# A change to a kernel

A Trainium2 kernel in raw Bass. Each change is traced through the code before it is run; then its result is given, and at the end why.

## The inputs

From the reference program:

~~~python
D_MODEL = 2048
BATCH = 1
SEQ = 256
DEPTH = 1
D_MIX = D_MODEL
D_POOL = D_MIX // 2
POOL_WINDOWS = (2, 4, 8, 16)
N_POOL_GROUPS = len(POOL_WINDOWS)
POOL_GROUP = D_POOL // N_POOL_GROUPS
D_ATTN = D_MIX - D_POOL
HEAD_DIM = 128
N_HEADS = D_ATTN // HEAD_DIM
IDX_HEADS = 16
IDX_DIM = 64
TOPK_MAX = 256
Q_BLOCK = 128
D_FF = 5632
CONV_WIDTH = 3
EPS = 1e-6
D_IN = D_POOL + 3 * D_ATTN + IDX_HEADS * IDX_DIM + IDX_DIM + IDX_HEADS
MOBA_HEADS = 8
MOBA_HEAD_DIM = 128
MOBA_WIDTH = MOBA_HEADS * MOBA_HEAD_DIM
MOBA_BLOCK = 256
MOBA_TOPK = 3
MOBA_Q_CHUNK = 64
PARTIAL_ROPE_DIM = MOBA_HEAD_DIM // 4
MLA_HEADS = 8
MLA_NOPE_DIM = 128
MLA_ROPE_DIM = 64
MLA_V_DIM = 128
MLA_Q_RANK = 512
MLA_KV_RANK = 256
MLA_WIDTH = MLA_HEADS * MLA_V_DIM
MLA_Q_BLOCK = 128
ROPE_THETA = 500000.0
D_FF_2 = -(-8 * D_MODEL // (3 * 256)) * 256
N_BRANCHES = 2
IN_SIZES = (MOBA_WIDTH, MOBA_WIDTH, MOBA_WIDTH, MLA_Q_RANK, MLA_KV_RANK, MLA_ROPE_DIM, N_BRANCHES * D_MODEL)
def setup_inputs(seed=0):
    out = dict(first_inputs(seed))
    for name, value in second_inputs(seed + 1).items():
        if name != "x":
            out[name + "_2"] = value
    return out
def setup_inputs(seed=0):
    import zlib
    import numpy as np
    out = dict(_drawn_inputs(seed))
    spreads = {}
    factors = {'pool_scale': 4.567,
     'q_norm_g': 8.0,
     'k_norm_g': 8.0,
     'ffn_norm_g': 3.956,
     'conv_b': 7.842,
     'attn_norm_2': 8.0,
     'q_norm_2': 8.0,
     'kv_norm_2': 8.0,
     'ffn_norm_2': 4.745,
     'final_norm_2': 2.813}
    for name, (base, spread) in spreads.items():
        noise = np.random.default_rng([zlib.crc32(name.encode()), seed]).standard_normal(out[name].shape)
        drawn = base * np.exp(spread * noise) if base else spread * noise
        out[name] = jnp.asarray(drawn.astype(out[name].dtype))
    for name, factor in factors.items():
        out[name] = (out[name] * factor).astype(out[name].dtype)
    return out
~~~

## The kernel

This version passes the check below. Parts that the changes do not touch are left out, as marked.

~~~python
import concourse.bass as bass
from concourse import mybir
from contextlib import ExitStack
import math
import numpy as np
F32 = mybir.dt.float32
F32R = mybir.dt.float32r
I32 = mybir.dt.int32
ALU = mybir.AluOpType
ACT = mybir.ActivationFunctionType
AX = mybir.AxisListType
P = 128
S = 256
NT = S // P
D = 2048
KT = D // P
CW = 512
KC = 2
KC_KW = 8
RING = 4
LEAD = 3
DFF = 5632
FT = DFF // P
PAIRS = DFF // CW
HD = 128
NH = 8
TOPK = 64
IDX_HEADS, IDX_DIM = 16, 64
KW = IDX_DIM + IDX_HEADS
WINDOWS = (2, 4, 8, 16)
ROPE_A, ROPE_B = 32, 64
EPS = 1e-6
FMIN = -3.4028234663852886e38
ROPE_THETA = 500000.0
ROUND = 1.5 * 2.0 ** 23
# ... lines 36 to 42 stand in the diff
CT = 2 * DFF // P
def rel_unit(u):
    return (0, 8 * u, 8, P) if u < 2 else (1, 4 * (u - 2), 4, S)
def plan():
    groups, first, at = [], [], {}
    def group(*g):
        first.append(first[-1] + len(groups[-1][3]) if groups else 0)
        groups.append(g)
        return first[-1] + len(g[3])
    def put(n, *step):
        at.setdefault(n, []).append(step)
    whole = list(range(KT // KC))
    def copy_out(n, kind, *dest):
        put(n, "evac", kind, len(groups) - 1, *dest)
        if kind == "stage" and dest[0] in ("q1", "k1"):
            put(n + 1, "headsq", dest[0], len(groups) - 1)
            put(n + 3, "headscale", dest[0], len(groups) - 1)
            put(n + 4, "turn_copy", dest[0], len(groups) - 1)
            put(n + 5, "copy2", *dest)
        elif kind == "stage" and dest[0] in ("qa", "ka"):
            put(n + 1, "rope", "a", len(groups) - 1)
            put(n + 4, "turn_copy", dest[0], len(groups) - 1)
            put(n + 5, "copy2", *dest)
        elif kind == "stage" and dest[0] == "qr":
            put(n + 1, "rope", "b", len(groups) - 1)
            put(n + 4, "turn_copy", dest[0], len(groups) - 1)
            put(n + 5, "copy2", *dest)
        elif kind == "stage":
            put(n + 1, "turn_copy", dest[0], len(groups) - 1)
            put(n + 2, "copy2", *dest)
# ... lines 73 to 81 left out
    def residual(n, g, b, gain):
# ... lines 83 to 86 left out
            put(b + 2, "split_x", n, gain, 0)
            put(b + 3, "split_x", n, gain, 1)
        else:
# ... lines 90 to 114 stand in the diff
                attend(b + 2 - 4 * half, "one", 2 * half); attend(b + 10 - 4 * half, "one", 2 * half + 1)
    for n in range(2):
        b = group("w_in", CW * n, CW, whole, "x")
        put(b, "evac", "stage", len(groups) - 1)
# ... lines 119 to 141 left out
    for name, col in (("qa", 0), ("ka", 1024), ("va", 2048)):
# ... lines 143 to 148 left out
    for name, col in (("qa", 0), ("ka", 1024), ("va", 2048)):
# ... lines 150 to 181 left out
        self.now, self.i, self.per = 0, None, 0
# ... lines 183 to 189 left out
def two_layer_kernel(nc, a, out):
    groups, first, at, up1, up2, n_end = plan()
# ... lines 192 to 196 left out
    with ctx:
        def sb(name, shape, dt=F32, c=ctx):
            return c.enter_context(nc.sbuf_tensor(name, shape, dt))
        def sem(name):
            return ctx.enter_context(nc.semaphore(name))
# ... lines 202 to 204 left out
        xT_hi, xT_lo = xT[:, :, 0], xT[:, :, 1]
        w_raw = sb("w_raw", [P, RING, KC, CW])
        w_hi, w_lo = sb("w_hi", [P, RING, KC, CW], F32R), sb("w_lo", [P, RING, KC, CW], F32R)
        stage = sb("stage", [P, 2, NT, CW])
# ... lines 209 to 212 left out
        cols = sb("cols", [P, G_ROWS + 4 * CT])
# ... lines 214 to 219 left out
        lsum, lmean = sb("lsum", [P, 2, NT]), sb("lmean", [P, 2, NT])
        lrstd = sb("lrstd", [P, 2, NT])
        negmax, psum_, pinv = sb("negmax", [P, 4]), sb("p_sum", [P, 4]), sb("p_inv", [P, 4])
# ... lines 223 to 228 stand in the diff
                v1 = sb("v1", [P, NT, NH * HD], F32, q)
                with ExitStack() as s:
                    qiT = sb("qiT", [P, IDX_HEADS // 2, S], F32, s)
# ... lines 232 to 235 left out
                isc = sb("isc", [P, KEYS], F32, q)
# ... lines 237 to 258 left out
                vb = sb("vb", [P, 2, NT, 2 * HD], F32, q)
                krT = sb("krT", [P, 2, S], F32, q)
                rtmp = sb("rtmp", [P, 2, CW], F32, q)
# ... lines 262 to 268 stand in the diff
        rel = half_a.rearrange("p a b -> p (a b)")
        last = stage[:].rearrange("p g t c -> p g (t c)")
        spare = w_raw[:].rearrange("p r k n -> p r (k n)")
        fgain = halves[:].rearrange("p s a b -> p (s a b)")
        acc = [[ctx.enter_context(nc.psum_tensor(f"acc{g}{t}", [P, CW], F32)) for t in range(NT)] for g in range(2)]
        T = [ctx.enter_context(nc.psum_tensor(f"bank{b}", [P, CW], F32)) for b in range(4)]
# ... lines 275 to 286 stand in the diff
        consts_set, squared, mean_ready, rstd_ready = sem("consts_set"), sem("squared"), sem("mean_ready"), sem("rstd_ready")
        split_full, split_hi, split_lo = sem("split_full"), sem("split_hi"), sem("split_lo")
        copy_full, copy_done = sem("copy_full"), sem("copy_done")
        heads_mean, heads_rstd, heads_scaled, roped = sem("heads_mean"), sem("heads_rstd"), sem("heads_scaled"), sem("roped")
        rel_full, rel_done, isc_added = sem("rel_full"), sem("rel_done"), sem("isc_added")
        scores_full, scores_masked, exp_done, p_ready = sem("scores_full"), sem("scores_masked"), sem("exp_done"), sem("p_ready")
        lat_mean, lat_rstd = sem("lat_mean"), sem("lat_rstd")
        gates_open, mixed, kr_zeroed = sem("gates_open"), sem("mixed"), sem("kr_zeroed")
        spread_full, spread_done, lows_out, joined = sem("spread_full"), sem("spread_done"), sem("lows_out"), sem("joined")
        conv_seeded, conv_done, silu_done = sem("conv_seeded"), sem("conv_done"), sem("silu_done")
        up_banks = [[*acc[par], *((T[2], T[3]) if par == G_UP1 % 2 else (T[0], T[1]))] for par in range(2)]
        hidden, hidden_hi, f_ready = sem("hidden"), sem("hidden_hi"), sem("f_ready")
        dve_step, pool_step, normalised = sem("dve_step"), sem("pool_step"), sem("normalised")
        normalised_act = sem("normalised_act")
        first_tile_done, last_added, last_squared, last_rstd, before_ready, root_ready = (sem(n) for n in (
# ... lines 302 to 326 left out
                c.now, c.i, c.per = start[k] + per[k] * (PAIRS - 1), None, 0
        @block.sync
# ... lines 329 to 337 stand in the diff
                sp.dma_start(w_raw[:, 0, 1], v[:, 1]).then_inc(w_loaded[0], 16)
                chunk.now += 1
            def load(name, col, width, c):
                if chunk.now >= RING:
                    sp.wait_ge(w_split_lo, chunk.value(1 - RING))
                slot = chunk.now % RING
                views = weight_view(name, col, width, c)
                for k, v in enumerate(views):
# ... lines 346 to 352 left out
                    sp.dma_start(d, v).then_inc(w_loaded[slot], 16)
# ... lines 354 to 359 left out
            while g < len(groups):
# ... lines 361 to 363 left out
                elif g == G_UP2:
                    with_loop(sp, {"chunk": chunk}, lambda j: pair(j, "w_gate_2", 0, "w_up_2", 0), {"chunk": 16})
                    g += 2 * PAIRS
# ... lines 367 to 377 stand in the diff
                            load(name, col, width, c)
                        if name == "w_down_2" and col == 0 and c == 16:
                            sp.dma_start(fgain, a["final_norm_2"].rearrange("(a n) -> a n", a=1).to_broadcast([P, D]))\
                              .then_inc(fgain_loaded, 16)
                    g += 1
            def store(t, lo_, hi_):
                sp.dma_start(out[0, t * P:(t + 1) * P, lo_:hi_], x[:, t, lo_:hi_]).then_inc(stored, 16)
            sp.wait_ge(normalised, 1)
            store(0, 0, 2 * CW)
            sp.wait_ge(normalised, 2)
            sp.wait_ge(normalised_act, 1)
            store(0, 2 * CW, D)
            sp.wait_ge(normalised, 3)
            store(1, 0, 2 * CW)
            sp.wait_ge(normalised, 4)
            store(1, 3 * CW, D)
# ... lines 394 to 403 stand in the diff
            pool.dma_start(pos_i[:], a["positions_2"][0, :].rearrange("(t p) -> p t", p=P),
                           allow_slow_non_contiguous=True).then_inc(const_loaded, 16)
            n_rstd, n_heads, n_roped, n_lat, steps = [0], [0], [0], [0], [0]
            def step(ins):
# ... lines 408 to 418 left out
            def on_rstd():
# ... lines 420 to 426 left out
            def on_rope(kind, g):
                pool.wait_ge(acc_taken[g % 2], 2 * (g // 2 + 1))
                pool.wait_ge(tables, 2)
                for t in range(NT):
# ... lines 431 to 444 left out
                    if steps[0]:
                        pool.wait_ge(pool_step, steps[0])
# ... lines 447 to 450 left out
                    pool.wait_ge(pool_step, steps[0])
# ... lines 452 to 461 left out
                pool.wait_ge(pool_step, steps[0])
                pool.sem_inc(roped, 1)
            mine = {"headsq": on_heads, "rstd": on_rstd, "rstd0": on_rstd, "lat_rstd": on_lat, "rope": on_rope}
            for n in range(n_end + 8):
                for step_, *args in at.get(n, []):
                    if step_ == "isc" and args[0] == 5:
                        pool.wait_ge(rel_full, 6)
                        pool.dma_start(pool_w[:], a["pool_w"].rearrange("w (k p) d -> p w k d", p=P)).then_inc(pool_loaded, 16)
# ... lines 470 to 476 left out
                pool.tensor_tensor(last_r[:, t:t + 1], sumsq[:, t, 3:4], minus_half[:, 0:1], ALU.pow).then_inc(last_rstd, 1)
        @block.tensor
# ... lines 479 to 491 stand in the diff
                slot = chunk.now % RING
                for t in range(NT):
                    o = acc[g][t][:, 0:width]
# ... lines 495 to 499 left out
            def last_columns(t, c, par, ends):
                slot = (chunk.now + c) % RING
                kt = (FT // KC - RING + c) * KC
                for k in range(KC):
                    h, l = f_hi[:, kt + k, t * P:(t + 1) * P], f_lo[:, kt + k, t * P:(t + 1) * P]
                    pe.matmul(acc[par][t][:], h, w_hi[:, slot, k], start=False, stop=False)
# ... lines 506 to 525 stand in the diff
                hi, lo = in_slot(w_hi, slot, KW), in_slot(w_lo, slot, KW)
                for k in range(KC_KW):
                    kt = c * KC_KW + k
                    h, l, o = hi[:, k * KW:(k + 1) * KW], lo[:, k * KW:(k + 1) * KW], acc[g][0][0:KW, 0:S]
# ... lines 530 to 533 left out
            def stationary(kind, kt):
# ... lines 535 to 544 left out
                if kind == "cq":
                    return cqT[:, 0, kt], cqT[:, 1, kt]
                return ckvT[:, 0, kt], ckvT[:, 1, kt]
            def stream(g, width, ks, kind, need=None, steps=None, table=True):
                if g is None or g >= 2:
# ... lines 550 to 560 stand in the diff
                        last = columns(c, k, width, stationary(kind, kc * KC + k),
                                       c == 0 and k == 0, c == len(ks) - 1 and k == KC - 1, group.now % 2)
                    if kind == "kw":
                        last = kw_columns(c, group.now % 2)
# ... lines 565 to 570 left out
                if g == len(groups) - 1:
                    for c in range(RING):
                        pe.wait_ge(w_split_lo, chunk.value(c + 1))
                        last = last_columns(0, c, group.now % 2, c == RING - 1)
                    last.then_inc(first_tile_done, 1)
                    for c in range(RING):
# ... lines 577 to 589 stand in the diff
                for t in range(NT):
                    last = turn(0, t * KW, stage[0:KW, g % 2, 0, t * P:(t + 1) * P], KW)
                last.then_inc(kw_turned, 1)
                free[0] = (kw_scaled, NT)
            def turn_ki():
                wait_bank(0)
                turn(0, 0, kdup[:, 0])
                turn(0, P, kdup[:, 1]).then_inc(copy_full, 1)
                copies.now += 1
                free[0] = (copy_done, copies.now)
            def four(bank, pick, done, n):
                for cc in range(2):
                    for t in range(NT):
                        last = turn(bank, cc * S + t * P, pick(cc, t))
                last.then_inc(done, 1)
            def turn_copy(name, g):
                if name in ("q1", "k1"):
                    scaled_n[0] += 1
                    pe.wait_ge(heads_scaled, scaled_n[0])
                elif name in ("qa", "ka", "qr"):
                    roped_n[0] += 1
                    pe.wait_ge(roped, roped_n[0])
# ... lines 612 to 618 left out
            def on_rel(u):
# ... lines 620 to 638 left out
            def on_scores(which, pair):
                wait_bank(2, 3)
                pe.wait_ge(copy_done, copies.now)
                for blk in range(2):
                    nk = P * (blk + 1)
                    for j in range(2):
                        q, k, _ = operands(which, pair, j)
# ... lines 646 to 731 left out
            def on_turn_kr():
                wait_bank(0)
                roped_n[0] += 1
                pe.wait_ge(roped, roped_n[0])
                turn(0, 0, krd[:, 0])
                turn(0, P, krd[:, 1]).then_inc(copy_full, 1)
                copies.now += 1
                free[0] = (copy_done, copies.now)
            def on_turn_kn(k, g):
                wait_bank(0)
                pe.wait_ge(acc_taken[g % 2], 2 * (g // 2 + 1))
# ... lines 743 to 749 stand in the diff
            def run(n):
                for step_, *args in at.get(n, []):
                    if step_ in mine:
                        mine[step_](*args)
            def warm(count):
# ... lines 755 to 776 stand in the diff
                taken_before(par)
                pe.wait_ge(split_lo, splits.value())
                for b in range(2):
                    four(b, lambda cc, t: stage[:, 0, t, (2 * b + cc) * P:(2 * b + cc + 1) * P], split_full, 1)
                splits.now += 2
            def up_turned(par, need, table):
                pe.wait_ge(acc_taken[par], 2 * group.turns(2))
                for c in range(KT // KC):
                    if need and c in need:
                        pe.wait_ge(*need[c])
                    pe.wait_ge(w_split_lo, chunk.value(1))
                    slot = chunk.now % RING
                    for whole in ((True, False) if c % 2 == 0 else (False, True)):
                        for k in range(KC):
                            kt = c * KC + k
# ... lines 792 to 816 left out
            def feed_forward(need):
# ... lines 818 to 824 left out
                counts = {"chunk": chunk, "group": group, "splits": splits}
                with_loop(pe, counts, pair, {"chunk": 16, "group": 2, "splits": 2})
                return {1: lambda: turn_product(1 - par)}
            g, steps = 0, None
# ... lines 829 to 839 stand in the diff
                    need = {c: (f_ready, c // 2 + 1) for c in range(0, FT // KC, 2)}
                elif name == "w_down_2" and col == 0:
                    need = {c: (split_lo, now - 2 * (PAIRS - 1) + c + 1) for c in range(FT // KC)}
                elif name == "w_uq_2" and col == 0:
                    need = {0: (split_lo, lats[0])}
                elif name == "w_ukv_2" and col == 0:
                    need = {0: (split_lo, lats[1])}
                elif name == "w_branch_a_2" and col == 0:
                    need = {0: (split_lo, now)}
# ... lines 849 to 851 left out
                elif g == G_UP2:
                    steps = feed_forward(need)
                    g += 2 * PAIRS
                else:
                    stream(g, width, ks, kind, need, steps)
                    steps = None
# ... lines 858 to 861 left out
        def _(act):
            chunk, loads = Count(), [Count() for _ in range(RING)]
            splits, copies, joins, convs, hiddens = Count(), Count(), Count(), Count(), Count()
            n_rstd, n_squared, n_att, n_rel = [0], [0], [0], [0]
            def split(name, width):
                slot = chunk.now % RING
                loads[slot].now += 2 if name == "w_uq_2" else 1
                act.wait_ge(w_loaded[slot], loads[slot].sixteens())
                if chunk.per or chunk.now >= RING:
                    act.wait_ge(w_used, chunk.value(1 - RING))
                act.activation(in_slot(w_hi, slot, width), in_slot(w_raw, slot, width), ACT.Copy).then_inc(w_split_hi, 1)
                chunk.now += 1
# ... lines 874 to 877 left out
            def on_evac(kind, g, *dest):
                finished(g)
                name, _, width, _, _ = groups[g]
# ... lines 881 to 883 left out
                for t in range(NT):
                    scale = rstd[:, t:t + 1]
                    if name in ("w_uq_2", "w_ukv_2"):
                        k = 0 if name == "w_uq_2" else 1
                        scale = lrstd[:, k, t:t + 1]
# ... lines 889 to 914 left out
            def on_copy2(name, half):
                act.wait_ge(gqk_ready, 1)
                for b in range(2):
                    dest, k = {"qi": (qiT, 4), "q1": (q1T, 4), "k1": (k1T, 4), "qa": (qaT, 0), "ka": (kaT, 0),
                               "qn": (qnT, 4), "qr": (qrT, 0)}[name]
                    scale = {"k1": gqk[:], "qa": HD ** -0.5, "qn": (HD + ROPE_B) ** -0.5, "qr": (HD + ROPE_B) ** -0.5}.get(name, 1.0)
# ... lines 921 to 952 left out
            def high(outs, bank, gain=None):
                splits.now += 1
                act.wait_ge(split_full, splits.now)
                n = len(outs)
                for k, o in enumerate(outs):
                    w = CW // n
                    scale = 1.0 if gain is None else cols[:, gain + k:gain + k + 1]
                    last = act.activation(o, T[bank][:, k * w:(k + 1) * w], ACT.Copy, scale=scale)
                last.then_inc(split_hi, 1)
# ... lines 962 to 988 left out
            def on_lat_square(kind, g):
                act.wait_ge(*taken(g))
                k, w = (0, 512) if kind == "cq" else (1, 256)
# ... lines 992 to 1004 stand in the diff
            def on_angles():
                act.wait_ge(angles, 1)
# ... lines 1007 to 1013 left out
            mine = {"evac": on_evac, "copy_kw": on_copy_kw, "copy_ki": on_copy_ki, "copy2": on_copy2, "relu": on_relu, "exp": on_exp,
                    "copy_p": on_copy_p, "copy_d": on_copy_d, "copy_kr": on_copy_kr, "copy_kn": on_copy_kn,
# ... lines 1016 to 1046 stand in the diff
                    act.activation(stage[:, par].rearrange("p t c -> p (t c)")[:, q * S:(q + 1) * S],
# ... lines 1048 to 1054 stand in the diff
                    last = act.activation(dest[:, q], stage[:, par].rearrange("p t c -> p (t c)")[:, q * S:(q + 1) * S],
                                          ACT.Identity, scale=cols[:, bass.ds(j * 4 + (k + 2 * CT), 1)],
                                          bias=cols[:, bass.ds(j * 4 + (k + 3 * CT), 1)])
# ... lines 1058 to 1062 left out
            def hidden_high(j):
# ... lines 1064 to 1066 left out
                act.activation(f_hi[:, bass.ds(j * 4, 4)], half_b, ACT.Copy).then_inc(hidden_hi, 1)
            def gate_silu(par):
                act.wait_ge(w_used, chunk.value(-LEAD - 1))
                act.wait_ge(rstd_ready, n_rstd[0])
                for t in range(NT):
                    act.activation(half_a.rearrange("p (t a) b -> p t (a b)", t=NT)[:, t], acc[par][t][:], ACT.Silu,
                                   scale=rstd[:, t:t + 1]).then_inc(acc_taken[par], 1)
            def product_high(j):
                for b in range(2):
                    splits.now += 1
                    act.wait_ge(split_full, splits.value())
                    act.activation(f_hi[:, bass.ds(j * 4 + 2 * b, 2)].rearrange("p a b -> p (a b)"), T[b][:], ACT.Copy).then_inc(split_hi, 1)
            def feed_forward(layer, g0):
# ... lines 1080 to 1085 left out
                def pair(j):
                    first_ = isinstance(j, int)
                    steps = {} if first_ else value_steps(j - 1)
# ... lines 1089 to 1106 left out
            g, steps = 0, {}
            while g < len(groups):
                if g in (G_UP1, G_UP2):
                    steps = feed_forward(1 if g == G_UP1 else 2, g)
                    g += 2 * PAIRS
                    continue
# ... lines 1113 to 1121 stand in the diff
                        steps[c - LEAD]()
                steps = {}
                g += 1
            for n in range(n_end - LEAD, n_end + 8):
                run(n)
            act.wait_ge(root_ready, 2)
            for t in range(NT):
# ... lines 1129 to 1132 left out
                act.activation(v, v, ACT.Copy, scale=last_r[:, t:t + 1]).then_inc(normalised_act, 1)
# ... lines 1134 to 1136 left out
        def _(dve):
            chunk = Count()
            step_n, splits, lows, convs, seeds, hiddens, silus = (Count() for _ in range(7))
# ... lines 1140 to 1145 left out
            def split(width):
                slot = chunk.now % RING
                chunk.now += 1
                dve.wait_ge(w_split_hi, chunk.value())
                dve.tensor_tensor(in_slot(w_lo, slot, width), in_slot(w_raw, slot, width),
                                  in_slot(w_hi, slot, width).bitcast(F32), ALU.subtract).then_inc(w_split_lo, 1)
# ... lines 1152 to 1239 left out
            def low(outs, his, bank, gain=None):
                splits.now += 1
                dve.wait_ge(split_hi, splits.now)
                n = len(outs)
                for k, (o, h) in enumerate(zip(outs, his)):
                    w = CW // n
                    b = T[bank][:, k * w:(k + 1) * w]
                    if gain is None:
                        last = dve.tensor_tensor(o, b, h.bitcast(F32), ALU.subtract)
                    else:
                        last = dve.scalar_tensor_tensor(o, b, cols[:, gain + k:gain + k + 1], h.bitcast(F32),
                                                        ALU.mult, ALU.subtract)
                last.then_inc(split_lo, 1)
# ... lines 1253 to 1280 left out
            def on_angles():
# ... lines 1282 to 1297 left out
            def on_times_gain(n):
# ... lines 1299 to 1307 left out
                if n == 2:
                    link(dve.tensor_reduce(sum_before, sumsq[:, :, 0:3], AX.X, ALU.add))
                    linked()
                    dve.tensor_scalar(sum_before, sum_before, D * EPS, None, ALU.add).then_inc(before_ready, 1)
            def on_rstd():
                n_squared[0] += 8
                mean(n_squared[0])
            def on_lat_rstd(kind):
# ... lines 1316 to 1318 left out
                dve.tensor_scalar(lmean[:, k], lsum[:, k], 1.0 / (512, 256)[k], EPS, ALU.mult, ALU.add).then_inc(lat_mean, 1)
            def on_turn_kr():
                dve.memset(krT[:], 0.0).then_inc(kr_zeroed, 1)
            def on_mix_a(n, g):
                finished(g)
                dve.wait_ge(gates_open, n + 1)
                for t in range(NT):
                    v = gate[:, n, 0, t]
                    dve.tensor_tensor(v, acc[g % 2][t][:], v, ALU.mult).then_inc(acc_taken[g % 2], 1)
            def on_mix_b(n, g):
                finished(g)
                for t in range(NT):
                    v = gate[:, n, 1, t]
                    dve.tensor_tensor(v, acc[g % 2][t][:], v, ALU.mult).then_inc(acc_taken[g % 2], 1)
# ... lines 1333 to 1336 left out
            mine = {"evac_kw": on_evac_kw, "headsq": on_headsq, "headscale": on_headscale, "isc": on_isc, "topk": on_topk,
                    "select": on_select, "mask": on_mask, "norm": on_norm, "split_y": on_split_y, "split_x": on_split_x,
                    "split_pool": on_split_pool, "split_lat": on_split_lat, "split_mix": on_split_mix, "res": on_res,
                    "rstd": on_rstd, "lat_rstd": on_lat_rstd, "mix_a": on_mix_a, "turn_kr": on_turn_kr, "mix_b": on_mix_b,
                    "rstd0": on_rstd, "angles": on_angles, "times_gain": on_times_gain}
            def run(n):
# ... lines 1343 to 1364 stand in the diff
                for q in range(4):
                    lows.now += 1
# ... lines 1367 to 1374 left out
                dve.tensor_tensor(v, v, rstd_row[:].unsqueeze(1).to_broadcast([P, 4, S]), ALU.mult).then_inc(joined, 1)
# ... lines 1376 to 1390 left out
            def multiply():
# ... lines 1392 to 1394 left out
                dve.tensor_tensor(half_b, half_a, half_b, ALU.mult).then_inc(hidden, 1)
            def hidden_low(j):
# ... lines 1397 to 1399 left out
                dve.tensor_tensor(f_lo[:, v], half_b, f_hi[:, v].bitcast(F32), ALU.subtract).then_inc(f_ready, 1)
# ... lines 1401 to 1408 left out
            def product_low(j):
                for b in range(2):
                    splits.now += 1
                    dve.wait_ge(split_hi, splits.value())
                    v = bass.ds(j * 4 + 2 * b, 2)
                    dve.tensor_tensor(f_lo[:, v].rearrange("p a b -> p (a b)"), T[b][:],
                                      f_hi[:, v].rearrange("p a b -> p (a b)").bitcast(F32), ALU.subtract).then_inc(split_lo, 1)
            def feed_forward(layer, g0):
# ... lines 1417 to 1422 left out
                def pair(j):
                    first_ = isinstance(j, int)
                    steps = {} if first_ else value_steps(j - 1)
# ... lines 1426 to 1440 left out
            g, steps = 0, {}
            while g < len(groups):
                if g in (G_UP1, G_UP2):
                    steps = feed_forward(1 if g == G_UP1 else 2, g)
                    g += 2 * PAIRS
                    continue
# ... lines 1447 to 1455 stand in the diff
                        steps[c - LEAD]()
                steps = {}
                g += 1
            for n in range(n_end - LEAD, n_end + 8):
# ... lines 1460 to 1462 left out
            for t in range(NT):
# ... lines 1464 to 1474 left out
                dve.tensor_scalar(x[:, t, 0:2 * CW], x[:, t, 0:2 * CW], r, None, ALU.mult).then_inc(normalised, 1)
                dve.tensor_scalar(v, v, r, None, ALU.mult).then_inc(normalised, 1)
_WHOLE = ["x", "w_in", "pool_w", "w_out", "w_up", "w_down", "positions_2", "final_norm_2"]
_LAYER = ["w_in_2", "w_uq_2", "w_ukv_2", "w_branch_a_2", "w_branch_b_2", "w_out_2", "w_gate_2", "w_up_2", "w_down_2"]
_GAINS = ["attn_norm_g", "ffn_norm_g", "attn_norm_2", "ffn_norm_2", "pool_scale", "q_norm_2", "kv_norm_2", "q_norm_g", "k_norm_g"]
def shape_constants():
# ... lines 1481 to 1488 left out
    return {"c_ident": np.eye(P, dtype=np.float32),
            "c_causal": np.ascontiguousarray(np.concatenate([causal[0:P, 0:P], causal[P:, :]], axis=1)),
            "c_pool": pool, "c_freq": np.ascontiguousarray(np.broadcast_to(freq.astype(np.float32), (P, 48)))}
def kernel(**inputs):
    import concourse.bacc as bacc
    from concourse.bass_utils import run_bass_kernel_spmd
# ... lines 1495 to 1502 stand in the diff
        view = nc.dram_tensor(f"in_{name}", value.shape, mybir.dt.from_np(value.dtype), kind="ExternalInput").ap()
        views[name] = view[0] if name in _LAYER else view
    out = nc.dram_tensor("out_0", (1, S, D), F32, kind="ExternalOutput").ap()
# ... lines 1506 to 1508 left out
~~~

## The check

Each version is built for the chip and then run in the instruction-level simulator with its race detector on. The run must end, and the outputs must be finite and agree with the reference within bounds. A version can fail by a data race, a semaphore race, a deadlock, NaN or inf, wrong values, a read of memory that it has not written, or a refusal by the build. The simulator fills memory that was never written with NaN and refuses most reads of bytes that still belong to an earlier tile.

## Change 1, to the kernel above

~~~diff
--- before.py
+++ after.py
@@ -36,7 +36,7 @@
 TWO_PI = (6.28125, 1.93500518798828125e-3, 3.019915981956753e-07)
 BIG = 3.3e38
 KEYS = P + S
-X_PIECES = ((0, 256), (256, 512), (512, 1024), (1024, 1536), (1536, D))
+XT_PIECES = ((0, 2), (2, 4), (4, 8), (8, 12), (12, KT))
 G_ATTN1, G_FFN1, G_ATTN2, G_FFN2, G_POOL, G_CQ, G_CKV, G_Q, G_K = 0, 16, 32, 48, 64, 72, 76, 78, 79
 G_ROWS = 80
 CONV_COL = G_ROWS
@@ -90,25 +90,23 @@
             put(b + 3, "times_gain", n)
         if n == 3:
             put(b + 3, "rstd")
-    for n, step in enumerate((1, 2, 3, 5)):
-        put(step, "square0", n)
-    put(6, "rstd0")
-    put(6, "turn_taps"); put(7, "copy_taps")
+    for n in range(4):
+        put(8 + n, "square0", n)
+    put(12, "rstd0")
     for n in range(2):
         b = group("w_in", 4096 + CW * n, CW, whole, "x")
-        copy_out(b, "stage", "qi", n)
-        if n == 0:
-            b = group("w_in", 5120, KW, list(range(KT // KC_KW)), "kw")
-            put(b, "copy_kw", len(groups) - 1); put(b + 1, "turn_kw", len(groups) - 1); put(b + 1, "evac_kw")
-            put(b + 3, "turn_ki"); put(b + 4, "copy_ki")
+        copy_out(b + (5 if n == 0 else 0), "stage", "qi", n)
+    b = group("w_in", 5120, KW, list(range(KT // KC_KW)), "kw")
+    put(b, "copy_kw", len(groups) - 1); put(b + 1, "turn_kw", len(groups) - 1); put(b + 1, "evac_kw")
+    put(b + 3, "turn_ki"); put(b + 4, "copy_ki")
     for u in range(6):
-        put(b + 3 + 2 * u, "rel", u); put(b + 4 + 2 * u, "relu", u); put(b + 4 + 2 * u, "isc", u)
+        put(b + 5 + 2 * u, "rel", u); put(b + 6 + 2 * u, "relu", u); put(b + 6 + 2 * u, "isc", u)
     for half in range(2):
         for name, col in (("q1", 1024), ("k1", 2048), ("v1", 3072)):
             b = group("w_in", col + CW * half, CW, whole, "x")
             copy_out(b, "v" if name == "v1" else "stage", name, half)
             if name == "q1" and half == 0:
-                for r, n in enumerate((7, 8, 10, 12, 13, 14, 15, 16)):
+                for r, n in enumerate((9, 10, 11, 12, 13, 14, 15, 16)):
                     put(b + n, "topk", r)
                 put(b + 17, "select")
             if name == "v1":
@@ -223,6 +221,8 @@
         sum_before, last_r, plus_half = hsum[:, 0, 0:NT], hmean[:, 0, 0:NT], hrstd[:, 0, 0:1]
         sb("place_inner", [P, 16])
         with ExitStack() as r:
+            with ExitStack() as s:
+                x_in = sb("x_in", [P, KT, S], F32, s)
             y_hi, y_lo = sb("y_hi", [P, KT, S], F32R, r), sb("y_lo", [P, KT, S], F32R, r)
             with ExitStack() as q:
                 q1T, k1T = sb("q1T", [P, NH, S], F32, q), sb("k1T", [P, NH, S], F32, q)
@@ -262,7 +262,6 @@
         with ExitStack() as r:
             f_hi, f_lo = sb("f_hi", [P, FT, S], F32R, r), sb("f_lo", [P, FT, S], F32R, r)
             rstd_row = sb("rstd_row", [P, S], F32, r)
-        rows = stage[:, 0].rearrange("p a b -> p (a b)")
         junk = half_b.rearrange("p a b -> p (a b)")
         pbuf = half_a.rearrange("p a b -> p (a b)")[:, 0:2 * KEYS]
         pT = half_b.rearrange("p a b -> p (a b)")[:, 0:2 * KEYS]
@@ -275,12 +274,13 @@
         w_loaded = [sem(f"w_loaded{i}") for i in range(RING)]
         w_split_hi, w_split_lo, w_used = sem("w_split_hi"), sem("w_split_lo"), sem("w_used")
         acc_taken = [sem("acc_taken0"), sem("acc_taken1")]
-        x_loaded = [sem(f"x_loaded{n}") for n in range(5)]
+        x_in_loaded = [sem(f"x_in_loaded{n}") for n in range(len(XT_PIECES))]
+        x_loaded = [sem(f"x_loaded{n}") for n in range(4)]
+        x_first_hi, x_hi_ready, x_lo_ready = sem("x_first_hi"), sem("x_hi_ready"), sem("x_lo_ready")
         w_first_loaded, w_first_hi, w_first_lo = sem("w_first_loaded"), sem("w_first_hi"), sem("w_first_lo")
-        const_loaded, ident_loaded, rows_loaded, taps_loaded, pool_loaded = (sem(n) for n in (
-            "const_loaded", "ident_loaded", "rows_loaded", "taps_loaded", "pool_loaded"))
+        const_loaded, ident_loaded, gains_loaded, taps_loaded, pool_loaded = (sem(n) for n in (
+            "const_loaded", "ident_loaded", "gains_loaded", "taps_loaded", "pool_loaded"))
         fgain_loaded, stored = sem("fgain_loaded"), sem("stored")
-        cols_turned, cols_ready, taps_turned, taps_ready = (sem(n) for n in ("cols_turned", "cols_ready", "taps_turned", "taps_ready"))
         kw_turned, kw_scaled = sem("kw_turned"), sem("kw_scaled")
         gqk_ready, angles, tables = sem("gqk_ready"), sem("angles"), sem("tables")
         warm_set = sem("warm_set")
@@ -329,9 +329,11 @@
         def _(sp):
             chunk = Count()
             def load_x(n):
-                lo_, hi_ = X_PIECES[n]
-                sp.dma_start(x[:, :, lo_:hi_],
-                             a["x"][0].rearrange("(t p) d -> p t d", p=P)[:, :, lo_:hi_]).then_inc(x_loaded[n], 16)
+                sp.dma_start(x[:, :, n * CW:(n + 1) * CW],
+                             a["x"][0].rearrange("(t p) d -> p t d", p=P)[:, :, n * CW:(n + 1) * CW]).then_inc(x_loaded[n], 16)
+            def load_turned(n):
+                lo_, hi_ = XT_PIECES[n]
+                sp.dma_start(x_in[:, lo_:hi_], a["x_turned"].rearrange("(k p) s -> p k s", p=P)[:, lo_:hi_]).then_inc(x_in_loaded[n], 16)
             def load_first(name, col):
                 v = weight_view(name, col, CW, 0)[0]
                 sp.dma_start(w_raw[:, 0, 0], v[:, 0]).then_inc(w_first_loaded, 16)
@@ -367,11 +369,10 @@
                 else:
                     name, col, width, ks, _ = groups[g]
                     for c in ks:
-                        if chunk.now < 3:
-                            load_x(chunk.now)
-                        elif chunk.now == 4:
-                            load_x(3)
-                            load_x(4)
+                        if chunk.now in (1, 2, 4, 5):
+                            load_turned({1: 1, 2: 2, 4: 3, 5: 4}[chunk.now])
+                        elif chunk.now in (7, 8, 9, 10):
+                            load_x(chunk.now - 7)
                         if chunk.now == 0:
                             load_first(name, col)
                         else:
@@ -394,10 +395,8 @@
             sp.wait_ge(stored, 16 * 5)
         @block.gpsimd
         def _(pool):
-            pool.wait_ge(w_split_lo, 1)
-            pool.dma_start(rows[0:CT, P:5 * P].rearrange("p (k c) -> p k c", c=P),
-                           a["taps"].rearrange("k (r c) -> r k c", c=P)).then_inc(taps_loaded, 16)
-            pool.wait_ge(w_split_lo, 8)
+            pool.wait_ge(w_split_lo, 16)
+            pool.dma_start(cols[:, CONV_COL:], a["columns"][:, CONV_COL:]).then_inc(taps_loaded, 16)
             pool.dma_start(causal[:], a["c_causal"]).then_inc(const_loaded, 16)
             pool.dma_start(pool_m[:], a["c_pool"]).then_inc(const_loaded, 16)
             pool.dma_start(cos[:, 0, :], a["c_freq"]).then_inc(const_loaded, 16)
@@ -479,13 +478,16 @@
         def _(pe):
             chunk, group, splits, copies = Count(), Count(), Count(), Count()
             rels, atts, pvs, lats = Count(), Count(), [0], []
-            roped_n, scaled_n, mix_n = [0], [0], [0]
+            roped_n, scaled_n, mix_n, turned_any = [0], [0], [0], []
             free = {}
             def wait_bank(*banks):
                 for b in banks:
                     if b in free:
                         pe.wait_ge(*free[b])
             def turn(bank, pos, src, part=P):
+                if not turned_any:
+                    pe.wait_ge(ident_loaded, 16)
+                    turned_any.append(True)
                 return pe.transpose(T[bank][:, pos:pos + part], src, ident[0:part, 0:part])
             def columns(c, k, width, operand, start, stop, g):
                 hi, lo = operand
@@ -506,20 +508,24 @@
                     pe.matmul(acc[par][t][:], h, w_lo[:, slot, k], start=False, stop=False)
                     last = pe.matmul(acc[par][t][:], l, w_hi[:, slot, k], start=False, stop=ends and k == KC - 1)
                 return last
-            def first_columns():
-                for k in range(KC):
-                    pe.wait_ge(*((w_first_hi, 1) if k == 0 else (w_split_hi, 1)))
-                    if k == 0:
-                        pe.wait_ge(split_hi, 1)
-                    for t in range(NT):
-                        pe.matmul(acc[0][t][:], xT_hi[:, k, t * P:(t + 1) * P], w_hi[:, 0, k], start=k == 0, stop=False)
-                    if k == 0:
-                        pe.wait_ge(split_lo, 1)
-                    for t in range(NT):
-                        pe.matmul(acc[0][t][:], xT_lo[:, k, t * P:(t + 1) * P], w_hi[:, 0, k], start=False, stop=False)
-                    pe.wait_ge(*((w_first_lo, 1) if k == 0 else (w_split_lo, 1)))
-                    for t in range(NT):
-                        last = pe.matmul(acc[0][t][:], xT_hi[:, k, t * P:(t + 1) * P], w_lo[:, 0, k], start=False, stop=False)
+            def first_columns(c):
+                slot = chunk.now % RING
+                parts = [(0,), (1,)] if c == 0 else [(0, 1)]
+                for ks in parts:
+                    kts = KC * c + ks[-1] + 1
+                    both = [(k, t) for k in ks for t in range(NT)]
+                    pe.wait_ge(*((w_first_hi, 1) if c == 0 and ks == (0,) else (w_split_hi, c + 1)))
+                    pe.wait_ge(*((x_first_hi, kts) if c == 0 else (x_hi_ready, kts - KC)))
+                    for k, t in both:
+                        pe.matmul(acc[0][t][:], xT_hi[:, KC * c + k, t * P:(t + 1) * P], w_hi[:, slot, k],
+                                  start=c == 0 and k == 0, stop=False)
+                    pe.wait_ge(x_lo_ready, kts)
+                    for k, t in both:
+                        pe.matmul(acc[0][t][:], xT_lo[:, KC * c + k, t * P:(t + 1) * P], w_hi[:, slot, k], start=False, stop=False)
+                    pe.wait_ge(*((w_first_lo, 1) if c == 0 and ks == (0,) else (w_split_lo, c + 1)))
+                    for k, t in both:
+                        last = pe.matmul(acc[0][t][:], xT_hi[:, KC * c + k, t * P:(t + 1) * P], w_lo[:, slot, k],
+                                         start=False, stop=c == KT // KC - 1 and k == KC - 1)
                 return last
             def kw_columns(c, g):
                 slot = chunk.now % RING
@@ -550,11 +556,11 @@
                     pe.wait_ge(acc_taken[group.now % 2], 2 * group.turns(2))
                 in_turn = ks[:-RING] if g == len(groups) - 1 else ks
                 for c, kc in enumerate(in_turn):
-                    starting = g == 0 and c == 0
+                    starting = g == 0
                     if need and c in need:
                         pe.wait_ge(*need[c])
                     if starting:
-                        last = first_columns()
+                        last = first_columns(c)
                     else:
                         pe.wait_ge(w_split_lo, chunk.value(1))
                     for k in range(0 if kind == "kw" or starting else KC):
@@ -577,13 +583,6 @@
                         last_columns(1, c, group.now % 2, c == RING - 1).then_inc(w_used, 1)
                     chunk.now += RING
                 group.now += 1
-            def on_turn_taps():
-                wait_bank(0)
-                pe.wait_ge(taps_loaded, 16)
-                for k in range(4):
-                    last = turn(0, k * CT, rows[0:CT, (k + 1) * P:(k + 2) * P], CT)
-                last.then_inc(taps_turned, 1)
-                free[0] = (taps_ready, 1)
             def turn_kw(g):
                 wait_bank(0)
                 pe.wait_ge(acc_taken[g % 2], 2 * (g // 2 + 1))
@@ -743,7 +742,7 @@
                 four(0, lambda cc, t: stage[:, g % 2, t, 2 * cc * P:(2 * cc + 1) * P], copy_full, 1)
                 copies.now += 1
                 free[0] = (copy_done, copies.now)
-            mine = {"turn_taps": on_turn_taps, "turn_kw": turn_kw, "turn_ki": turn_ki, "turn_copy": turn_copy, "rel": on_rel, "scores": on_scores,
+            mine = {"turn_kw": turn_kw, "turn_ki": turn_ki, "turn_copy": turn_copy, "rel": on_rel, "scores": on_scores,
                     "turn_p": on_turn_p, "pv": on_pv, "pool_d": on_pool_d, "pool_y": on_pool_y,
                     "turn_x": on_turn_x, "turn_lat": on_turn_lat, "turn_mix": on_turn_mix,
                     "turn_kr": on_turn_kr, "turn_kn": on_turn_kn, "spread": on_spread}
@@ -755,22 +754,7 @@
                 for _ in range(count):
                     pe.matmul(acc[1][0][:], w_lo[:, RING - 1, 0, 0:P], w_lo[:, RING - 1, 0], start=True, stop=True)
             pe.wait_ge(warm_set, 1)
-            warm(6)
-            pe.wait_ge(rows_loaded, 16)
-            pe.wait_ge(ident_loaded, 16)
-            turn(0, 0, rows[0:G_ROWS, 0:P], G_ROWS).then_inc(cols_turned, 1)
-            free[0] = (cols_ready, 1)
-            def turn_input(m):
-                piece = m if m < 2 else 1 + m // 2
-                pe.wait_ge(x_loaded[piece], 16)
-                b = (m + 1) % 4
-                wait_bank(b)
-                four(b, lambda cc, t: x[:, t, (2 * m + cc) * P:(2 * m + cc + 1) * P], split_full, 1)
-                splits.now += 1
-                free[b] = (split_lo, splits.now)
-            turn_input(0)
-            warm(3)
-            turn_input(1)
+            warm(8)
             def taken_before(par):
                 pe.wait_ge(acc_taken[par], 2 * group.turns(2, -1) + 2)
             def turn_product(par):
@@ -829,11 +813,8 @@
             while g < len(groups):
                 name, col, width, ks, kind = groups[g]
                 now, need = splits.now, {}
-                if g == 0:
-                    need = {c: (split_lo, c + 1) for c in range(1, 8)}
-                    steps = {c: lambda m=c + 2: turn_input(m) for c in range(6)}
-                elif name == "w_out" and col == 0:
-                    need = {0: (split_lo, 13), 5: (split_lo, 14), 6: (split_lo, 15), 7: (split_lo, 16)}
+                if name == "w_out" and col == 0:
+                    need = {0: (split_lo, 5), 5: (split_lo, 6), 6: (split_lo, 7), 7: (split_lo, 8)}
                 elif g in (G_UP1, G_UP2, G_IN2) or name == "w_out_2" and col == 0:
                     need = {0: (split_lo, now), 6: (split_lo, now + 1), 7: (split_lo, now + 2)}
                 elif name == "w_down" and col == 0:
@@ -992,13 +973,11 @@
                 for t in range(NT):
                     square(stage[:, g % 2, t, 0:w], t, lsum[:, k, t:t + 1])
             def on_square0(n):
+                act.wait_ge(x_loaded[n], 16)
                 for t in range(NT):
                     square(x[:, t, n * CW:(n + 1) * CW], t, sumsq[:, t, n:n + 1])
             def on_rstd():
                 n_rstd[0] += 1
-            def on_copy_taps():
-                act.wait_ge(taps_turned, 1)
-                act.activation(cols[:, CONV_COL:CONV_COL + 4 * CT], T[0][:, 0:4 * CT], ACT.Copy).then_inc(taps_ready, 1)
             def on_copy_spread():
                 act.wait_ge(spread_full, 1)
                 act.activation(rstd_row[:], T[0][:, 0:S], ACT.Copy).then_inc(spread_done, 1)
@@ -1016,31 +995,31 @@
                     "split_y": on_split_y, "split_x": on_split_x, "split_pool": on_split_pool,
                     "split_lat": on_split_lat, "split_mix": on_split_mix, "square": on_square,
                     "lat_square": on_lat_square, "rstd": on_rstd, "sigmoid": on_sigmoid,
-                    "square0": on_square0, "rstd0": on_rstd, "copy_taps": on_copy_taps, "angles": on_angles,
+                    "square0": on_square0, "rstd0": on_rstd, "angles": on_angles,
                     "copy_spread": on_copy_spread}
             def run(n):
                 for step_, *args in at.get(n, []):
                     if step_ in mine:
                         mine[step_](*args)
-            def input_high(m):
-                high([xT_hi[:, 2 * m], xT_hi[:, 2 * m + 1]], (m + 1) % 4, G_ATTN1 + 2 * m)
+            def input_high(c):
+                if any(lo_ == KC * c for lo_, _ in XT_PIECES):
+                    act.wait_ge(x_in_loaded[[lo_ for lo_, _ in XT_PIECES].index(KC * c)], 16)
+                for kt in range(KC * c, KC * (c + 1)):
+                    act.activation(xT_hi[:, kt], x_in[:, kt], ACT.Copy,
+                                   scale=cols[:, G_ATTN1 + kt:G_ATTN1 + kt + 1]).then_inc(x_hi_ready, 1)
+            act.dma_start(cols[:, 0:G_ROWS], a["columns"][:, 0:G_ROWS]).then_inc(gains_loaded, 16)
+            act.dma_start(x_in[:, 0:KC], a["x_turned"].rearrange("(k p) s -> p k s", p=P)[:, 0:KC]).then_inc(x_in_loaded[0], 16)
             act.dma_start(ident[:], a["c_ident"]).then_inc(ident_loaded, 16)
-            act.dma_start(rows[0:G_ROWS, 0:P], a["gains"]).then_inc(rows_loaded, 16)
-            act.wait_ge(cols_turned, 1)
-            act.activation(cols[:, 0:G_ROWS], T[0][:, 0:G_ROWS], ACT.Copy).then_inc(cols_ready, 1)
-            act.wait_ge(cols_ready, 1)
-            input_high(0)
             act.wait_ge(w_first_loaded, 16)
             act.activation(w_hi[:, 0, 0], w_raw[:, 0, 0], ACT.Copy).then_inc(w_first_hi, 1)
             loads[0].now += 1
             act.wait_ge(w_loaded[0], loads[0].sixteens())
             act.activation(w_hi[:, 0, 1], w_raw[:, 0, 1], ACT.Copy).then_inc(w_split_hi, 1)
             chunk.now += 1
-            input_high(1)
-            split("w_in", CW)
-            for m in (2, 3):
+            act.wait_ge(gains_loaded, 16)
+            for c in range(1, LEAD + 1):
+                input_high(c)
                 split("w_in", CW)
-                input_high(m)
             def move_lows(par):
                 act.wait_ge(w_used, chunk.value(-LEAD - 1))
                 for q in range(4):
@@ -1048,7 +1027,7 @@
                                    up_banks[par][q][:, S:2 * S], ACT.Copy).then_inc(lows_out, 1)
             def seed(par, dest, j, base):
                 joins.now += 1
-                act.wait_ge(taps_ready, 1)
+                act.wait_ge(taps_loaded, 16)
                 act.wait_ge(joined, joins.value())
                 for q in range(4):
                     k = CONV_COL + base + q
@@ -1113,9 +1092,9 @@
                 name, _, width, ks, _ = groups[g]
                 for c in range(len(ks)):
                     if chunk.now < first[g] + c + 1:
-                        split(name, width)
                         if g == 0:
                             input_high(c)
+                        split(name, width)
                     if chunk.now - 1 - LEAD >= 0:
                         run(first[g] + c - LEAD)
                     if c - LEAD in steps:
@@ -1343,22 +1322,28 @@
                 for step_, *args in at.get(n, []):
                     if step_ in mine:
                         mine[step_](*args)
-            def input_low(m):
-                low([xT_lo[:, 2 * m], xT_lo[:, 2 * m + 1]], [xT_hi[:, 2 * m], xT_hi[:, 2 * m + 1]], (m + 1) % 4, G_ATTN1 + 2 * m)
+            def input_low(kts):
+                for kt in kts:
+                    dve.wait_ge(*((x_first_hi, kt + 1) if kt < KC else (x_hi_ready, kt + 1 - KC)))
+                    dve.scalar_tensor_tensor(xT_lo[:, kt], x_in[:, kt], cols[:, G_ATTN1 + kt:G_ATTN1 + kt + 1],
+                                             xT_hi[:, kt].bitcast(F32), ALU.mult, ALU.subtract).then_inc(x_lo_ready, 1)
             dve.memset(w_lo[:, RING - 1, 0].bitcast(F32), 1.0).then_inc(warm_set, 1)
             dve.memset(minus_half[:], -0.5).then_inc(consts_set, 1)
-            dve.wait_ge(cols_ready, 1)
-            input_low(0)
+            dve.wait_ge(gains_loaded, 16)
+            dve.wait_ge(x_in_loaded[0], 16)
+            for kt in range(KC):
+                dve.tensor_scalar(xT_hi[:, kt], x_in[:, kt], cols[:, G_ATTN1 + kt:G_ATTN1 + kt + 1], None,
+                                  ALU.mult).then_inc(x_first_hi, 1)
+            input_low((0,))
             dve.wait_ge(w_first_hi, 1)
             dve.tensor_tensor(w_lo[:, 0, 0], w_raw[:, 0, 0], w_hi[:, 0, 0].bitcast(F32), ALU.subtract).then_inc(w_first_lo, 1)
+            input_low((1,))
             chunk.now += 1
             dve.wait_ge(w_split_hi, chunk.value())
             dve.tensor_tensor(w_lo[:, 0, 1], w_raw[:, 0, 1], w_hi[:, 0, 1].bitcast(F32), ALU.subtract).then_inc(w_split_lo, 1)
-            input_low(1)
-            split(CW)
-            for m in (2, 3):
+            for c in range(1, LEAD + 1):
+                input_low((KC * c, KC * c + 1))
                 split(CW)
-                input_low(m)
             dve.tensor_tensor(gqk[:], cols[:, G_Q:G_Q + 1], cols[:, G_K:G_K + 1], ALU.mult).then_inc(gqk_ready, 1)
             def join(par):
                 h = stage[:, par].rearrange("p t c -> p (t c)")
@@ -1447,9 +1432,9 @@
                 name, _, width, ks, _ = groups[g]
                 for c in range(len(ks)):
                     if chunk.now < first[g] + c + 1:
+                        if g == 0:
+                            input_low((KC * c, KC * c + 1))
                         split(width)
-                        if g == 0:
-                            input_low(c)
                     if chunk.now - 1 - LEAD >= 0:
                         run(first[g] + c - LEAD)
                     if c - LEAD in steps:
@@ -1495,8 +1480,10 @@
     nc = bacc.Bacc("TRN2", target_bir_lowering=False, num_devices=1)
     arrays, views = {}, {}
     laid_out = {n: inputs[n] for n in _WHOLE + _LAYER}
-    laid_out["gains"] = np.concatenate([np.reshape(inputs[n], (-1, P)) for n in _GAINS])
-    laid_out["taps"] = np.concatenate([inputs["conv_w"], np.reshape(inputs["conv_b"], (1, -1))])
+    laid_out["x_turned"] = inputs["x"][0].T
+    gains = np.concatenate([np.reshape(inputs[n], (-1, P)) for n in _GAINS])
+    taps = np.concatenate([inputs["conv_w"], np.reshape(inputs["conv_b"], (1, -1))])
+    laid_out["columns"] = np.concatenate([gains, np.reshape(taps, (-1, P))]).T
     for name, value in (laid_out | shape_constants()).items():
         value = np.ascontiguousarray(value)
         arrays[f"in_{name}"] = value
~~~

### Trace

1. The hunks in order.
 - `XT_PIECES` replaces `X_PIECES`.
 - `plan` moves `square0` to 8..11 and `rstd0` to 12, drops the tap turn, moves kw behind both qi groups, and shifts rel, relu, isc and topk.
 - `x_in` is opened and closed before `y_hi`; `rows` goes.
 - Semaphores: `x_in_loaded`, `x_first_hi`, `x_hi_ready`, `x_lo_ready`, `gains_loaded` come; `cols_*`, `rows_loaded`, `taps_turned` and `taps_ready` go.
 - SP loads transposed x, then x.
 - Pool loads the tap columns straight into `cols`.
 - PE: `turn` waits for the identity once, `first_columns(c)` serves all of group 0, `turn_input` and the gain turn go, `warm(8)` stays, and `w_out` needs drop by 8.
 - ACT and DVE split x from `x_in`.
 - The host lays out `x_turned` and `columns`.

2. Layout of `columns`. Gains give 80 rows of 128. Taps are 4 x 11264, so 352 rows, in the order k*88 + r. The transpose is [128, 432], and `cols` has 80 + 4*88 = 432 columns. The old turn put `taps[k, r*128+c]` at column `CONV_COL + k*CT + r`; the new load agrees.

3. Does `x_in` alias something live? It takes 16*256*4 = 16384 bytes, the size of `y_hi`, and its stack closes at once, so `y_hi` lies over it. `y_hi` is written in the attention part, long after. ACT's own reads of `x_in` end in `x_hi_ready` and DVE's in `x_lo_ready`, and PE awaits both before the group 0 matmuls that feed any y. Ordered.

4. Pieces. ACT loads kt 0..1; SP loads kt 2..3 at chunk 1, 4..7 at chunk 2, 8..11 at chunk 4 and 12..15 at chunk 5. `input_high(c)` waits when 2c is a piece's start: c = 1, 2, 4, 6 with pieces 1..4. For c = 3, 5, 7 the earlier wait covers. DVE waits `x_in_loaded[0]` for kt 0..1, and later goes through `x_hi_ready`. Each kt has its writer before its reader.

5. Counts in `first_columns`. At c = 0, `x_first_hi` reaches 1 then 2. At c = 1, kts = 4 and `x_hi_ready` must reach 2, which ACT gives after kt 2 and 3. At c = 7, kts = 16: 14 high increments and 16 low ones, which the loops produce. `w_split_hi` at c = 7 is 8. `start` holds only at c = 0, k = 0, one per bank `acc[0][t]`, so the accumulation stays intact.

6. Deadlock in the new order? ACT's first loop does x then w for c = 1..3, DVE does low x then low w. ACT needs only loads there. In the main loop chunk 4 waits `w_used` 1, from PE's first chunk, which needs `x_lo_ready` 2 and `w_split_lo` 1, both produced earlier by DVE. Group 0's evac moves to step 13, after `rstd0` at 12; SP issues the x loads at chunks 7..10, and chunk 10 needs only `w_split_lo` 7. PE at group 2 needs the evac of group 0, and ACT reaches step 13 at chunk 16, whose split needs `w_used` 13, within group 1. No cycle shows.

7. kw as group 2. `turn_kw` waits `acc_taken[0]` for 2*(2//2+1) = 4: two from qi 0's evac, two from kw's copy. Steps: qi 0 at 13/14/15, qi 1 at 16/17/18, kw at 18/19, ki at 21/22, rel from 23. PE and ACT keep the same copy order, so the `copies` counts match. The `on_rel` lines are left out.

8. x in SBUF. `square0` waits `x_loaded[n]`; its `squared` count reaches DVE's mean, ordering later residual writes on DVE after the loads. Tap readers follow ACT's `seed` wait on `taps_loaded` of 16. `w_out` needs: 13..16 minus the eight removed splits gives 5..8.

9. The removed blocks carried waits. PE's old opening ran `warm(6)`, turned the gains with `cols_turned`, ran `turn_input(0)`, `warm(3)`, `turn_input(1)`. Who relied on these? The warm matmul reads `w_lo[:, RING - 1, 0, 0:P]` and `w_lo[:, RING - 1, 0]`, slot 3, k = 0. DVE writes that slot first by the memset, ordered by `warm_set`, then again when it splits chunk 3. Question: what orders the second write after PE's reads?

10. Old path: DVE's `input_low(1)` waited `split_hi` 2, ACT's increment waited `split_full` 2, and PE gave that after `warm(3)`. The chunk 3 split came later on DVE, so all warm reads were done.

11. New path: DVE's loop `for c in range(1, LEAD + 1)` with LEAD = 3 splits chunks 1, 2 and 3 into slots 1, 2 and 3. Before slot 3, DVE has waited for `gains_loaded`, `x_in_loaded[0]`, `x_first_hi`, `w_first_hi`, `w_split_hi` up to 4 and `x_hi_ready` up to 6. Those come from DMAs, ACT or DVE itself. ACT up to chunk 3 waits for `w_first_loaded`, `w_loaded[...]`, `gains_loaded`, `x_in_loaded[...]`; its `w_used` wait holds only under `chunk.per or chunk.now >= RING`, false for 1..3. SP's `w_split_lo` wait begins at chunk 4 and comes from DVE.

12. Does PE signal anything earlier? `warm` has no `then_inc`, and PE's first printed increment after it is from chunk 0 of `stream`, which none of those engines awaits before slot 3 is written. The Trainium skill's architecture page says engines run in parallel and meet only through semaphores. So PE's warm reads of `w_lo[:, 3, 0]` and DVE's `tensor_tensor` into `in_slot(w_lo, 3, CW)` have no ordering edge. Eight short matmuls probably end first in time, but nothing enforces it.

13. Operands: DVE `tensor_scalar` and `scalar_tensor_tensor` read SBUF with a [P, 1] scalar and write F32R tiles, both legal. DMAs touch SBUF only.

14. Weighing: counts, layout and the aliasing of `x_in` hold. The one open place is the warm-up read of slot 3 against DVE's write for chunk 3, where the removed turns had supplied the order. It is unordered on every schedule, so a race detector is expected to report a data race early in the run. The remaining doubt is whether detection needs actual overlap in time.

Verdict before the run: it fails with a data race (chance of passing: 14 in 100).

### Result

The version failed with a data race.

~~~text
RaceCondition: Single-core race (core 0)
WRITE(w_lo) without proper synchronization with prior op READ(w_lo) which is PE instruction #8, but this WRITE is only synchronized with PE instructions through #0.
Prior Instruction I-1535 :  PE Matmult out=[dt.float32@acc10_set:[[512, 128], [1, 512]]] in=[dt.float32r@w_lo_set+3072:[[4096, 128], [1, 512]], dt.float32r@w_lo_set+3072:[[4096, 128], [1, 128]]] start_tensor_calc=True stop_tensor_calc=True tile_size=(128, 128) tile_position=(0, 0) 
Current Instruction I-12619 : DVE TensorTensor wait:S[w_split_hi]>=4 out=[dt.float32r@w_lo_set+3072:[[4096, 128], [1, 1024]]] in=[dt.float32@w_raw_set+3072:[[4096, 128], [1, 1024]], dt.float32@w_hi_set+3072:[[4096, 128], [1, 1024]]] op=AluOpType.subtract  update:S[w_split_lo]++1
~~~

## Trying a fix

Steps 9 to 12 found this fault. The message's DVE TensorTensor, waiting for `w_split_hi` 4, is chunk 3's split into slot 3; PE #8 is the eighth `warm` matmul, reading `w_lo` at +3072. One repair is a PE completion signal awaited before that split.

~~~diff
--- before.py
+++ after.py
@@ -284,5 +284,5 @@
         kw_turned, kw_scaled = sem("kw_turned"), sem("kw_scaled")
         gqk_ready, angles, tables = sem("gqk_ready"), sem("angles"), sem("tables")
-        warm_set = sem("warm_set")
+        warm_set, warm_read = sem("warm_set"), sem("warm_read")
         consts_set, squared, mean_ready, rstd_ready = sem("consts_set"), sem("squared"), sem("mean_ready"), sem("rstd_ready")
         split_full, split_hi, split_lo = sem("split_full"), sem("split_hi"), sem("split_lo")
@@ -753,7 +753,8 @@
             def warm(count):
                 for _ in range(count):
-                    pe.matmul(acc[1][0][:], w_lo[:, RING - 1, 0, 0:P], w_lo[:, RING - 1, 0], start=True, stop=True)
+                    last = pe.matmul(acc[1][0][:], w_lo[:, RING - 1, 0, 0:P], w_lo[:, RING - 1, 0], start=True, stop=True)
+                return last
             pe.wait_ge(warm_set, 1)
-            warm(8)
+            warm(8).then_inc(warm_read, 1)
             def taken_before(par):
                 pe.wait_ge(acc_taken[par], 2 * group.turns(2, -1) + 2)
@@ -1344,4 +1345,6 @@
             for c in range(1, LEAD + 1):
                 input_low((KC * c, KC * c + 1))
+                if c == RING - 1:
+                    dve.wait_ge(warm_read, 1)
                 split(CW)
             dve.tensor_tensor(gqk[:], cols[:, G_Q:G_Q + 1], cols[:, G_K:G_K + 1], ALU.mult).then_inc(gqk_ready, 1)
~~~

The eighth warm matmul completes after the first seven, so its increment covers all eight reads, and DVE awaits it just before writing slot 3. PE's warm-up depends only on `warm_set`, which DVE gives earlier, so no cycle arises. One semaphore is added. The main risk is a second fault in the moved kw, rel and topk steps, whose bodies are partly left out; the printed counts agree, which favours a pass. Chance of passing: 80 in 100.

The patched version passed the check.

The run confirms that a PE completion awaited before chunk 3's split is enough for the check; the patched version was not run on a chip. It cures the fault, since one engine signal now orders all eight reads before the overwrite. It gives up only the overlap of that DVE split, and of the DVE work queued behind it, with the warm-up. ACT could instead take the wait before its own chunk 3 split, on which DVE's split already waits through `w_split_hi`; that form was not run.

## Why change 1 failed

A semaphore that orders a first write before a read says nothing about the next write to the same bytes; where another engine than the reader makes that write, it needs a signal raised after the read, directly or through a chain of waits. `warm_set` is of the first kind.

Before the change the second kind came from `turn_input(1)`, queued on PE after the last warm matmul: its `split_full` led through ACT's `split_hi` to DVE's `input_low(1)`, which stood ahead of every ring split from chunk 1 on.

On a chip the unordered read is real but appears harmless: DVE's write does not depend on it, and the warm result in `acc[1][0]` is overwritten when group 1 begins with its start flag. Not run.

The trace in hindsight. Steps 9 to 12 decided it: the lost chain through `split_full` and `split_hi`, then the list of DVE's remaining waits up to `w_split_hi` 4 and `x_hi_ready` 6, which recounts correctly. Step 12 calls PE's first increment "first printed increment", but the increment in `stream` for chunk 0 stands in left-out lines; the printed text shows only that `warm` has no `then_inc`. Step 7's claim of two increments "from kw's copy" and step 8's use of the `squared` count also lean on left-out bodies. The result settles step 14's doubt: the message objects to missing synchronisation, "only synchronized with PE instructions through #0", and cites no overlap in time. Step 1's "`warm(8)` stays" is inexact: the code before had `warm(6)` and `warm(3)`, and the change puts one `warm(8)` in their place. The patched version keeps the other traced changes.

To carry over. When a change removes an engine's handshake, check what else it ordered: here warm-up reads of a ring slot relied on a turn's semaphore before another engine refilled that slot.
